# Gated-linear-attention state products split over two PSUM banks, and the per-head state and output steps rescheduled across the engines

A Trainium2 kernel in raw Bass, reviewed for correctness before it was run.

## The reference

~~~python
import jax, jax.numpy as jnp
from jax import lax
import numpy as np
D_MODEL = 2048
BATCH = 1
SEQ = 1024
DEPTH = 1
DEC_BATCH = 1
DEC_SEQ = 64
PAST_LEN = 1024
CHUNK = 64
WINDOW = 128
WIN_CHUNKS = WINDOW // CHUNK
HEAD_DIM = 64
N_Q_HEADS = 16
N_KV_HEADS = 4
GQA_GROUP = N_Q_HEADS // N_KV_HEADS
ATTN_WIDTH = N_Q_HEADS * HEAD_DIM
KV_WIDTH = N_KV_HEADS * HEAD_DIM
GLA_HEADS = 4
GLA_DK = 512
GLA_DV = 1024
GLA_HK = GLA_DK // GLA_HEADS
GLA_HV = GLA_DV // GLA_HEADS
GLA_RANK = 16
GLA_TAU = 16.0
NORM_EPS = 1e-6
IN_SIZES = (ATTN_WIDTH, KV_WIDTH, KV_WIDTH, ATTN_WIDTH,
            GLA_DK, GLA_DK, GLA_DV, GLA_DV, GLA_RANK, D_MODEL, D_MODEL)
IN_COLS = sum(IN_SIZES)
kernel_name = 'hybrid_swa_sink_gla_stream_step'
def rms_norm(x, g):
    xf = x.astype(jnp.float32)
    y = xf * lax.rsqrt(jnp.mean(xf * xf, axis=-1, keepdims=True) + NORM_EPS)
    return (y * g.astype(jnp.float32)).astype(x.dtype)
def split_cols(p):
    idx = []
    acc = 0
    for s in IN_SIZES[:-1]:
        acc += s
        idx.append(acc)
    return jnp.split(p, idx, axis=-1)
def alibi_slopes():
    h = jnp.arange(1, N_Q_HEADS + 1, dtype=jnp.float32)
    return jnp.exp2(-8.0 * h / N_Q_HEADS).reshape(N_KV_HEADS, GQA_GROUP)
def banded_attention(q, k, v, sinks, q_pos, k_pos, k_valid):
    s = jnp.einsum('bnqkgd,bnskd->bnkgqs', q, k).astype(jnp.float32) * (HEAD_DIM ** -0.5)
    dist = jnp.abs(q_pos[:, None] - k_pos[None, :]).astype(jnp.float32)
    s = s - alibi_slopes()[:, :, None, None] * dist
    s = jnp.where(k_valid[None, :, None, None, None, :], s, -jnp.inf)
    sink = sinks.astype(jnp.float32).reshape(N_KV_HEADS, GQA_GROUP)[None, None, :, :, None, None]
    m = jnp.maximum(jnp.max(s, axis=-1, keepdims=True), sink)
    p = jnp.exp(s - m)
    p = p / (jnp.sum(p, axis=-1, keepdims=True) + jnp.exp(sink - m))
    return jnp.einsum('bnkgqs,bnskd->bnqkgd', p.astype(v.dtype), v)
def attn_prompt(q, k, v, sinks):
    B, S = q.shape[:2]
    nc = S // CHUNK
    qb = q.reshape(B, nc, CHUNK, N_KV_HEADS, GQA_GROUP, HEAD_DIM)
    pad = ((0, 0), (WIN_CHUNKS, 0), (0, 0), (0, 0), (0, 0))
    kp = jnp.pad(k.reshape(B, nc, CHUNK, N_KV_HEADS, HEAD_DIM), pad)
    vp = jnp.pad(v.reshape(B, nc, CHUNK, N_KV_HEADS, HEAD_DIM), pad)
    kb = jnp.concatenate([kp[:, j:j + nc] for j in range(WIN_CHUNKS + 1)], axis=2)
    vb = jnp.concatenate([vp[:, j:j + nc] for j in range(WIN_CHUNKS + 1)], axis=2)
    q_pos = WIN_CHUNKS * CHUNK + jnp.arange(CHUNK)
    k_pos = jnp.arange((WIN_CHUNKS + 1) * CHUNK)
    k_valid = (jnp.arange(nc)[:, None] - WIN_CHUNKS + k_pos[None, :] // CHUNK) >= 0
    o = banded_attention(qb, kb, vb, sinks, q_pos, k_pos, k_valid)
    return o.reshape(B, S, ATTN_WIDTH)
def attn_sample(q, k, v, cache_k, cache_v, sinks):
    B, T = q.shape[:2]
    L = cache_k.shape[1]
    k_all = jnp.concatenate([cache_k.astype(k.dtype), k], axis=1)
    v_all = jnp.concatenate([cache_v.astype(v.dtype), v], axis=1)
    q_pos = L + jnp.arange(T)
    k_pos = jnp.arange(L + T)
    k_valid = jnp.ones((1, L + T), dtype=bool)
    o = banded_attention(q[:, None], k_all[:, None], v_all[:, None], sinks, q_pos, k_pos, k_valid)
    return o.reshape(B, T, ATTN_WIDTH), k_all[:, T:], v_all[:, T:]
def gla_block(s0, blk):
    q, k, v, la = blk
    c = q.shape[2]
    b = jnp.cumsum(la, axis=2)
    causal = jnp.tril(jnp.ones((c, c), dtype=bool))[None, None, :, :, None]
    decay = jnp.where(causal, jnp.exp(jnp.minimum(b[:, :, :, None, :] - b[:, :, None, :, :], 0.0)), 0.0)
    scores = jnp.einsum('bhtd,bhsd,bhtsd->bhts', q, k, decay)
    o = jnp.einsum('bhts,bhsv->bhtv', scores, v) + jnp.einsum('bhtd,bhdv->bhtv', q * jnp.exp(b), s0)
    b_end = b[:, :, -1, :]
    s1 = jnp.exp(b_end)[..., None] * s0 + jnp.einsum('bhsd,bhsv->bhdv', k * jnp.exp(b_end[:, :, None, :] - b), v)
    return s1, o
def gla_mix(q, k, v, log_a, state):
    B, T, _ = q.shape
    blk = min(CHUNK, T)
    nb = T // blk
    def to_blocks(a, d):
        return a.astype(jnp.float32).reshape(B, nb, blk, GLA_HEADS, d).transpose(1, 0, 3, 2, 4)
    qb = to_blocks(q, GLA_HK) * (GLA_HK ** -0.5)
    kb = to_blocks(k, GLA_HK)
    vb = to_blocks(v, GLA_HV)
    lb = to_blocks(log_a, GLA_HK)
    if state is None:
        s0 = jnp.zeros((B, GLA_HEADS, GLA_HK, GLA_HV), jnp.float32)
    else:
        s0 = state.astype(jnp.float32)
    s1, ob = lax.scan(gla_block, s0, (qb, kb, vb, lb))
    o = ob.transpose(1, 0, 3, 2, 4).reshape(B, T, GLA_HEADS, GLA_HV)
    return o, s1
def trunk_layer(h, norm_pre, norm_post, w_in, b_gate, attn_sinks, w_forget_up, b_forget,
                gla_norm, w_branch_attn, w_branch_gla, w_out, cache_k, cache_v, state):
    B, T, _ = h.shape
    u = rms_norm(h, norm_pre)
    qa, ka, va, za, qg, kg, vg, zg, lr, ga, gg = split_cols(u @ w_in)
    qa = qa.reshape(B, T, N_KV_HEADS, GQA_GROUP, HEAD_DIM)
    ka = ka.reshape(B, T, N_KV_HEADS, HEAD_DIM)
    va = va.reshape(B, T, N_KV_HEADS, HEAD_DIM)
    if cache_k is None:
        oa = attn_prompt(qa, ka, va, attn_sinks)
        keep = min(WINDOW, T)
        new_k, new_v = ka[:, T - keep:], va[:, T - keep:]
    else:
        oa, new_k, new_v = attn_sample(qa, ka, va, cache_k, cache_v, attn_sinks)
    y_a = (oa * jax.nn.silu(za)) @ w_branch_attn
    log_a = jax.nn.log_sigmoid((lr @ w_forget_up + b_forget).astype(jnp.float32)) / GLA_TAU
    og, new_state = gla_mix(qg, kg, vg, log_a, state)
    og = rms_norm(og.astype(h.dtype), gla_norm).reshape(B, T, GLA_DV)
    y_g = (og * jax.nn.silu(zg)) @ w_branch_gla
    merged = jax.nn.sigmoid(ga + b_gate[:D_MODEL]) * y_a + jax.nn.sigmoid(gg + b_gate[D_MODEL:]) * y_g
    h = h + rms_norm(merged @ w_out, norm_post)
    return h, new_k, new_v, new_state.astype(h.dtype)
def setup_inputs(seed: int = 0) -> dict:
    key = jax.random.key(seed)
    ks = jax.random.split(key, 18)
    f32 = jnp.float32
    L = min(WINDOW, PAST_LEN)
    nrm = lambda k, shape: jax.random.normal(k, shape, f32)
    return {
        'x_prompt': nrm(ks[0], (BATCH, SEQ, D_MODEL)),
        'x_sample': nrm(ks[1], (DEC_BATCH, DEC_SEQ, D_MODEL)),
        'cache_k': nrm(ks[2], (DEPTH, DEC_BATCH, L, N_KV_HEADS, HEAD_DIM)),
        'cache_v': nrm(ks[3], (DEPTH, DEC_BATCH, L, N_KV_HEADS, HEAD_DIM)),
        'state_gla': nrm(ks[4], (DEPTH, DEC_BATCH, GLA_HEADS, GLA_HK, GLA_HV)),
        'norm_pre': 1.0 + 0.05 * nrm(ks[5], (DEPTH, D_MODEL)),
        'norm_post': 1.0 + 0.05 * nrm(ks[6], (DEPTH, D_MODEL)),
        'w_in': nrm(ks[7], (DEPTH, D_MODEL, IN_COLS)) * D_MODEL ** -0.5,
        'b_gate': 0.01 * nrm(ks[8], (DEPTH, 2 * D_MODEL)),
        'attn_sinks': 0.5 * nrm(ks[9], (DEPTH, N_Q_HEADS)),
        'w_forget_up': nrm(ks[10], (DEPTH, GLA_RANK, GLA_DK)) * GLA_RANK ** -0.5,
        'b_forget': 0.1 * nrm(ks[11], (DEPTH, GLA_DK)),
        'gla_norm': 1.0 + 0.05 * nrm(ks[12], (DEPTH, GLA_HV)),
        'w_branch_attn': nrm(ks[13], (DEPTH, ATTN_WIDTH, D_MODEL)) * ATTN_WIDTH ** -0.5,
        'w_branch_gla': nrm(ks[14], (DEPTH, GLA_DV, D_MODEL)) * GLA_DV ** -0.5,
        'w_out': nrm(ks[15], (DEPTH, D_MODEL, D_MODEL)) * D_MODEL ** -0.5,
    }
def reference(x_prompt, x_sample, cache_k, cache_v, state_gla, norm_pre, norm_post, w_in, b_gate,
              attn_sinks, w_forget_up, b_forget, gla_norm, w_branch_attn, w_branch_gla, w_out):
    h_p, h_s = x_prompt, x_sample
    kp_l, vp_l, sp_l, ks_l, vs_l, ss_l = [], [], [], [], [], []
    for l in range(DEPTH):
        w = (norm_pre[l], norm_post[l], w_in[l], b_gate[l], attn_sinks[l], w_forget_up[l],
             b_forget[l], gla_norm[l], w_branch_attn[l], w_branch_gla[l], w_out[l])
        h_p, kp, vp, sp = trunk_layer(h_p, *w, None, None, None)
        h_s, ks, vs, ss = trunk_layer(h_s, *w, cache_k[l], cache_v[l], state_gla[l])
        kp_l.append(kp); vp_l.append(vp); sp_l.append(sp)
        ks_l.append(ks); vs_l.append(vs); ss_l.append(ss)
    return (h_p, h_s, jnp.stack(kp_l), jnp.stack(vp_l), jnp.stack(sp_l),
            jnp.stack(ks_l), jnp.stack(vs_l), jnp.stack(ss_l))
_drawn_inputs = setup_inputs
def setup_inputs(seed=0):
    import zlib
    import numpy as np
    out = dict(_drawn_inputs(seed))
    spreads = {}
    factors = {'b_gate': 8.0, 'attn_sinks': 8.0}
    for name, (base, spread) in spreads.items():
        noise = np.random.default_rng([zlib.crc32(name.encode()), seed]).standard_normal(out[name].shape)
        drawn = base * np.exp(spread * noise) if base else spread * noise
        out[name] = __import__('jax').numpy.asarray(drawn.astype(out[name].dtype))
    for name, factor in factors.items():
        out[name] = (out[name] * factor).astype(out[name].dtype)
    return out
~~~

## The kernel before

This version failed with a data race:

~~~text
PsumBankConflict: PSUM bank conflict (core 0): PE WRITE(bank5) and the earlier PE WRITE(bank5) both use PSUM bank 5, partitions 0-31, and nothing orders them: the earlier instruction is PE instruction #10625 and engine PE is only synchronized with PE instructions through #10581. PSUM collision: two Tensor Engine matmuls from different row tiles (stationary operands at SBUF partitions 0 and 64, tiling mode 64x128) write the same PSUM bank quadrant (partitions 0-127 and 0-127) without ordering. The PE array runs different row tiles of one tiling mode concurrently; on trn2 this is NRT error 1004 (PSUM_COLLISION) at 4 or more fp32 columns per matmul and silently wrong sums at 1-2 columns. Order the two with a semaphore wait, or put them on different banks. (neuron-cc's scheduler fences such pairs, in a pass concourse does not run; Tile serializes the accesses to each PSUM bank.)
Prior Instruction I-24019 :  PE Matmult wait:S[attention_buffers_cleared]>=2 out=[dt.float32@bank5_set:[[512, 128], [1, 256]]] in=[dt.float32@vg_set:[[1024, 64], [1, 256]], dt.float32@kt_tok_set:[[512, 64], [1, 128]]] start_tensor_calc=True stop_tensor_calc=True tile_size=(64, 128) tile_position=(0, 0) 
[cut]
~~~

Parts that the change does not touch are left out, as marked.

~~~python
import concourse.bass as bass
from concourse import mybir
from contextlib import ExitStack
D_MODEL, SEQ, DEC, WINDOW = 2048, 1024, 64, 128
TOKENS = SEQ + DEC
HEADS, KV_HEADS, HEAD_DIM = 16, 4, 64
GROUP = HEADS // KV_HEADS
GLA_HEADS, GLA_DK, GLA_DV, RANK = 4, 128, 256, 16
TAU, EPS = 16.0, 1e-6
CHUNK = 64
P = 128
KT = D_MODEL // P
HK = KT // 2
GA, GAW = 4, TOKENS // 4
GRP = [(0, 364), (364, 362), (726, 362)]
GW = 364
T_Q, T_V, T_ZA, T_K, T_GQ, T_GK, T_GV, T_ZG = 0, 8, 10, 18, 20, 24, 28, 36
XA_SLOTS = 4
FORGET = [(0, 2), (2, 4), (4, 6), (6, 8), (8, 9)]
N_P = 44
MIX_W = 2 * GAW
N_GATE = 32
N_EARLY = 16
MIX_PAIRS = (N_P + N_EARLY) // 2
MIX_GROUPS = (1, 0)
MIX = len(MIX_GROUPS) * MIX_PAIRS
N_Q = 7
MIX_Q = N_Q * MIX
RING = 3
RAW_OF = (0, 5, 1, 2, 4, 3, 1)
HELD_OF = (0, 5, 2, 4, 1, 6, 3)
TURN = MIX_PAIRS
FORGET_AT = TURN + 2
SUMS_AT = 12
HELD_AT = 2
X_FIRST = 5
N_LATE = N_GATE - N_EARLY
SUBS = 4
N_OUT = D_MODEL // P
ROW_LATE, ROW_BRANCH, ROW_OUT = N_P + N_EARLY, N_P + N_GATE, N_P + N_GATE + N_OUT
PASS_GATE = 0
PASS_BRANCH = PASS_GATE + GA * N_LATE
PASS_OUT = PASS_BRANCH + N_OUT
N_IT = SEQ // P + 1
BLOCKS = 8
LEVELS = BLOCKS - 2
N_T = 15
STEPS = 26
MASKED = -1e30
ALONE = 3
WITH_LAST = (5, 5, 3)
JOINED = (19, 21, 25, 23)
LATE = (25,)
def alibi_slope(h):
    return 2.0 ** (-8.0 * (h + 1) / HEADS)
def weave(halves, it):
    if it is None:
        return [([], j) for j in range(halves)]
    joined = JOINED[:max(0, STEPS - halves)]
    groups = []
    for s in range(STEPS):
        if s in joined:
            groups[-1].append(s)
        else:
            groups.append([s])
    return [(sum((g for i, g in enumerate(groups) if i * halves // len(groups) == j), []), j) for j in range(halves)]
def build_trunk(nc, xT, w_tiles, w_lr, w_up, norms, bgate, sinks, gnorm, kT_cache, v_cache, state_in,
                ident_c, dist_c, decay_c, mask_c,
                yT, k_prompt, v_prompt, state_prompt, k_sample, v_old, v_new, state_sample):
    f32, f32r = mybir.dt.float32, mybir.dt.float32r
    ALU = mybir.AluOpType
    ACT = mybir.ActivationFunctionType
    AX = mybir.AxisListType
    p_dram = nc.dram_tensor("p_scratch", [N_P, P, TOKENS], f32).ap()
    g_dram = nc.dram_tensor("gate_scratch", [N_GATE, P, TOKENS], f32).ap()
    o_dram = nc.dram_tensor("o_scratch", [KT, P, TOKENS], f32).ap()
    m_dram = nc.dram_tensor("m_scratch", [KT, P, TOKENS], f32).ap()
    t_dram = nc.dram_tensor("mixed_tokens_scratch", [N_Q, P, HK, GAW], f32).ap()
    la_dram = nc.dram_tensor("la_scratch", [N_IT, P, GLA_HEADS * GLA_DK], f32).ap()
    with ExitStack() as ctx:
        def sb(name, shape, dt=f32, to=None):
            return (to or ctx).enter_context(nc.sbuf_tensor(name, shape, dt))
        def sem(name):
            return ctx.enter_context(nc.semaphore(name))
        w_raw = sb("w_raw", [P, 2, HK, P])
        w_hi = sb("w_hi", [P, 2, HK, P], f32r)
        w_lo = sb("w_lo", [P, 2, HK, P], f32r)
        stage = sb("stage", [P, TOKENS])
# ... lines 89 to 122 left out
        with ExitStack() as ph:
# ... lines 124 to 145 left out
            ob = sb("ob", [P, 8, P], f32, ph)
            vg = sb("vg", [P, GLA_HEADS * GLA_DV], f32, ph)
            ex = sb("ex", [P, 2, 2, BLOCKS, CHUNK], f32, ph)
            ebend = sb("ebend", [P, GLA_HEADS, 2], f32, ph)
# ... lines 150 to 154 left out
            gsc = sb("gsc", [P, GLA_HEADS, 2, CHUNK], f32, ph)
            kt_tok = sb("kt_tok", [P, GLA_HEADS, GLA_DK], f32, ph)
            gmean = sb("gmean", [P, GLA_HEADS], f32, ph)
            groot = sb("groot", [P, GLA_HEADS], f32, ph)
# ... lines 159 to 161 left out
            kw = sb("kw", [P, 2, 2 * P], f32, ph)
            st = sb("st", [P, 2, GLA_HEADS, GLA_DV], f32, ph)
            dist_sb = sb("dist", [P, 2 * P], f32, ph)
        os_ = s8[:].rearrange("p u i k -> p (u i k)").rearrange("p (a v) -> p a v", a=GLA_HEADS)
# ... lines 166 to 214 left out
        bank = [ctx.enter_context(nc.psum_tensor(f"bank{i}", [P, 512], f32)) for i in range(8)]
# ... lines 216 to 306 left out
        s_e = sem("decay_sums_done")
        s_ex = sem("decay_exps_done")
        s_qk = sem("decayed_qk_ready")
        s_gs = sem("gla_scores_done")
# ... lines 311 to 314 left out
        s_ds = sem("state_product_done")
        s_su = sem("state_updated")
        s_var = sem("gla_mean_squares_ready")
        s_gpw = sem("gla_roots_ready")
# ... lines 319 to 349 left out
        B_ORDER = [(h, g, j) for h in range(2) for g in range(3) for j in range(HK // 2)]
        M_ORDER = [(h, g, j) for g in range(3) for h in range(2) for j in range(HK // 2)]
        NX, NB = 0, len(B_ORDER)
        B_LOADS = [0] + [min(2 * j, max(4, j + 1)) for j in range(1, 2 * ALONE)]
        B_SPLITS = [max(0, j - 3) for j in range(2 * ALONE + 1)]
        B_EARLY = B_SPLITS[-1]
        NG = NB // 3
        X_AGAIN = KT // 2
# ... lines 358 to 367 left out
        def sequence(eng, attend):
# ... lines 369 to 371 left out
            with eng.Fori(1, GA - 1) as p:
                attend(2 * p, p, 0, half, fresh=True)
                attend(2 * p + 1, p, half, half, again=p + 1)
            attend(N_IT - 3, GA - 1, 0, WITH_LAST[0], fresh=True)
            attend(N_IT - 2, GA - 1, WITH_LAST[0], WITH_LAST[1])
            attend(N_IT - 1, GA - 1, WITH_LAST[0] + WITH_LAST[1], WITH_LAST[2], nxt=False)
# ... lines 378 to 380 left out
        def _(sp):
# ... lines 382 to 547 left out
            def load_branch(n):
# ... lines 549 to 551 left out
                sp.dma_start(b_slot[n % 4][:, :, 0:w], o_dram.rearrange("k p t -> p k t")[:, k:k + 2, a:a + w]).then_inc(s_y[n % 4], 16)
            def attend(it, p, m0, count, nxt=True, again=None, fresh=False):
                nq = DEC if isinstance(it, int) and it == N_IT - 1 else P
                if it is None:
                    store_gla(N_IT - 1, DEC)
                    sp.dma_start(state_sample.rearrange("h d v -> d h v"), st[:, 1]).then_inc(s_sst, 16)
                for steps, j in weave(SUBS * count, it):
# ... lines 559 to 577 left out
                    for s in steps:
# ... lines 579 to 581 left out
                        if s == 3 and isinstance(it, int) and it == N_IT - 1:
                            sp.wait_ge(s_su, 8 * it)
                            sp.dma_start(state_prompt.rearrange("h d v -> d h v"), st[:, 0]).then_inc(s_sst, 16)
                            sp.wait_ge(s_sst, 16)
# ... lines 586 to 671 left out
            for g in (1, 2):
                def pair(i):
                    for r in range(2):
                        m = 2 * i + r
# ... lines 676 to 683 left out
                def load_last(k):
                    a, w = GRP[2]
                    sp.dma_start(x_last[:, k:k + 4, 0:w], x_view[:, k:k + 4, a:a + w]).then_inc(s_xl, 16)
                pair(0)
                if g == 1:
                    sp.wait_ge(s_mo, 2 * KT)
                load_last(8 * (g - 1))
                with sp.Fori(1, KT // 2 - 1) as i:
                    pair(i)
                load_last(8 * (g - 1) + 4)
                pair(KT // 2 - 1)
            a, w = GRP[2]
            for i in range(KT // 2):
# ... lines 697 to 704 left out
        def _(act):
# ... lines 706 to 800 left out
            def step(s, it, nq, kts, nch):
# ... lines 802 to 821 left out
                                           ACT.Copy)
                    i.then_inc(s_tev, 1)
                if s < 8:
                    u = s
                    act.wait_ge(s_snm, 8 * it + u + 1)
                    ge(act, s_pt, N_T * it + u if u >= 2 else N_T * it)
                    for i in range(2):
                        act.activation(pb[0:nq, u % 2, i, lo:hi], s8[0:nq, u % 2, i, lo:hi], ACT.Exp,
                                       bias=nm[0:nq, u % 2, i:i + 1], scale=HEAD_DIM ** -0.5,
                                       accum_out=rsum[0:nq, u % 2, i:i + 1])
                    act.activation(esink[0:nq, u % 2], snm[0:nq, u % 2], ACT.Exp).then_inc(s_ep, 1)
                if s == 3:
                    act.wait_ge(s_qa, 16 * it + 16)
                    ge(act, s_z2, it)
                    act.activation(th[:, :, 0:nq], qa[:, 10:18, 0:nq], ACT.Tanh, scale=0.5).then_inc(s_tz, 1)
                if s == 7 and first:
                    act.wait_ge(s_bc, 32)
                    act.activation(decay[:], decay_raw, ACT.Copy).then_inc(s_dcy, 1)
                if s == 8:
                    act.wait_ge(s_lac, 16 * it + 16)
                    act.activation(lac_hi[0:nq], lac[0:nq], ACT.Copy).then_inc(s_lch, 1)
                if s in (9, 11, 13, 15):
                    hh = (s - 9) // 2
                    ge(act, s_qk, 4 * it + hh - 1)
                    for c in range(nch):
                        act.wait_ge(s_e, 8 * it + nch * hh + c + 1)
                        act.activation(ex[:, hh % 2, c], bank[c][:, :].rearrange("p (b t) -> p b t", t=CHUNK),
                                       ACT.Exp).then_inc(s_ex, 1)
                if s in (10, 12):
                    half = (s - 10) // 2
                    act.wait_ge(s_pt, N_T * it + (10, 12)[half])
                    act.activation(vg[0:nq, half * 512:half * 512 + 512], bank[2][0:nq, :], ACT.Copy).then_inc(s_tev, 1)
                if s in (11, 13, 15, 17):
                    hh = (s - 11) // 2
                    act.wait_ge(s_pt, N_T * it + (11, 13, 14, 15)[hh])
                    act.activation(kt_tok[0:nq, hh], bank[2][0:nq, 0:GLA_DK], ACT.Copy).then_inc(s_tev, 1)
                if s in (17, 21):
                    pair = (s - 17) // 4
                    act.wait_ge(s_o, 8 * it + 2 * nch * (pair + 1))
                    ps = bank[(3, 0)[pair]][0:nq, :].rearrange("p (i v) -> p i v", i=2)
                    for i in range(2):
                        hh = 2 * pair + i
                        ins = act.activation(sq[0:nq, hh], ps[:, i], ACT.Square, scale=(GLA_DK * GLA_DV) ** -0.5,
                                             accum_out=gmean[0:nq, hh:hh + 1])
                    ins.then_inc(s_oev, 1)
                if s == 23:
                    act.wait_ge(s_gpw, it + 1)
                    for hh in range(GLA_HEADS):
                        ps = bank[(3, 0)[hh // 2]][0:nq, :].rearrange("p (i v) -> p i v", i=2)
                        ins = act.activation(os_[0:nq, hh], ps[:, hh % 2], ACT.Copy, scale=groot[0:nq, hh:hh + 1])
                    ins.then_inc(s_t1, 1)
                if s == 19:
                    act.wait_ge(s_gl, 16 * it + 16)
                    act.wait_ge(s_zs, it + 1)
                    act.activation(th[:, :, 0:nq], gl[:, 16:24, 0:nq], ACT.Tanh, scale=0.5).then_inc(s_tg, 1)
            def remake(p, pieces, unit):
                for j in pieces:
                    slot = j % XA_SLOTS
                    act.wait_ge(s_mg, SUBS * unit + 1 + j // 2)
                    n = X_AGAIN * (p - 1) + j
                    act.wait_ge(s_xa[slot], 16 // XA_SLOTS * (n - slot) + 16)
                    for q in range(2):
                        i = act.activation(uh0[:, 2 * j + q, :], xa_slot[slot][:, q], ACT.Copy, scale=pre(2 * j + q))
                    i.then_inc(s_uhi, 1)
            def gate_tanh(unit, m):
                act.wait_ge(s_gz, unit + 1)
                slot = m % 2
                ge(act, s_gst[slot], 8 * (unit - slot))
                act.activation(stage2[:, slot * GAW:(slot + 1) * GAW], stage[:, slot * GAW:(slot + 1) * GAW], ACT.Tanh,
                               bias=bg_half[:, N_EARLY + m:N_EARLY + m + 1], scale=0.5).then_inc(s_th, 1)
            def hi_branch(n):
                h, g, j = B_ORDER[n]
                k, w = h * HK + 2 * j, GRP[g][1]
                act.wait_ge(s_y[n % 4], 16 * (n // 4) + 16)
                for q in range(2):
                    i = act.activation(bh[g][:, k + q, 0:w], b_slot[n % 4][:, q, 0:w], ACT.Copy)
                i.then_inc(s_bhi, 1)
            def attend(it, p, m0, count, nxt=True, again=None, fresh=False):
                kts, nch, nq = shape_of(it)
                for steps, j in weave(SUBS * count, it):
# ... lines 902 to 955 left out
            for g in (1, 2):
                def pair(i):
                    for r in range(2):
                        tile(g, 2 * i + r, r)
                pair(0)
                with act.Fori(1, KT // 2 - 1) as i:
                    pair(i)
                pair(KT // 2 - 1)
        @block.gpsimd
        def _(pool):
# ... lines 966 to 1006 left out
        def _(dve):
# ... lines 1008 to 1219 left out
            def step(s, it, nq, kts, nch):
# ... lines 1221 to 1268 left out
                if s == 8:
                    dve.wait_ge(s_lch, it + 1)
                    dve.tensor_tensor(lac_lo[0:nq], lac[0:nq], lac_hi[0:nq].bitcast(f32), ALU.subtract).then_inc(s_lcl, 1)
                if s in (10, 12, 14, 16):
                    hh = (s - 10) // 2
                    dve.wait_ge(s_ex, 8 * it + nch * (hh + 1))
                    ge(dve, s_pt, N_T * it + ((0, 0, 11, 13)[hh]))
                    ge(dve, s_o, 8 * it)
                    if hh == 0:
                        dve.wait_ge(s_gl, 16 * it + 16)
                    e = ex[:, hh % 2, 0:nch]
                    q, k = (gl[:, t + hh, 0:nq].rearrange("p (c t) -> p c t", t=CHUNK) for t in (0, 4))
                    wide = [P, nch, LEVELS, CHUNK]
                    dve.tensor_copy(ebend[:, hh, 0:nch].unsqueeze(2), e[:, :, 0, CHUNK - 1:CHUNK])
                    dve.tensor_tensor(qb[:, hh, 0:nch], e[:, :, 0], q, ALU.mult)
                    dve.tensor_tensor(kend[:, hh % 2, 0:nch], e[:, :, 7], k, ALU.mult)
                    dve.tensor_tensor(qe[:, hh % 2, 0:nch], e[:, :, 1:7], q.unsqueeze(2).to_broadcast(wide), ALU.mult)
                    dve.tensor_tensor(ke[:, hh % 2, 0:nch], e[:, :, 1:7], k.unsqueeze(2).to_broadcast(wide), ALU.mult).then_inc(s_qk, 1)
                if s in (11, 13, 15, 17):
                    hh = (s - 11) // 2
                    dve.wait_ge(s_gs, 4 * it + hh + 1)
                    ge(dve, s_gr, 4 * it + hh)
                    if first and hh == 0:
                        dve.wait_ge(s_bc, 32)
                        dve.wait_ge(s_clr, 2)
                    dve.tensor_tensor(tm[0:nq], bank[4][0:nq, 0:7 * CHUNK].rearrange("p (l t) -> p l t", l=7),
                                      mask[0:nq], ALU.mult).then_inc(s_gm, 1)
                    dve.wait_ge(s_gm, 4 * it + hh + 1)
                    dve.tensor_tensor(tm[0:nq, 0:3], tm[0:nq, 0:3], tm[0:nq, 3:6], ALU.add).then_inc(s_gt, 1)
                    dve.wait_ge(s_gt, 8 * it + 2 * hh + 1)
                    dve.tensor_tensor(tm[0:nq, 0:2], tm[0:nq, 0:2], tm[0:nq, 2:7:4], ALU.add).then_inc(s_gt, 1)
                    dve.wait_ge(s_gt, 8 * it + 2 * hh + 2)
                    for c in range(nch):
                        r = slice(c * CHUNK, (c + 1) * CHUNK)
                        ins = dve.tensor_tensor(gsc[r, hh, c], tm[r, 0], tm[r, 1], ALU.add)
                    ins.then_inc(s_gr, 1)
                if s in (13, 15, 17, 19):
                    hh = (s - 13) // 2
                    if final and hh == 0:
                        dve.wait_ge(s_sld, 16)
                    dve.wait_ge(s_ds, 4 * it + hh + 1)
                    if first and hh == 0:
                        dve.wait_ge(s_clr, 2)
                    for c in range(nch):
                        if c == 1:
                            dve.wait_ge(s_su, 8 * it + 2 * hh + 1)
                            dve.wait_ge(s_o, 8 * it + 2 * hh + 1)
                        dve.scalar_tensor_tensor(
                            out=st[:, 1 - c, hh], in0=st[:, c, hh], scalar=ebend[:, hh, c:c + 1],
                            in1=bank[5][:, :].rearrange("p (c v) -> p c v", c=2)[:, c],
                            op0=ALU.mult, op1=ALU.add).then_inc(s_su, 1)
                if s == 19:
                    silu_twice(s_tg, gl[:, 16:24, 0:nq], s_z2)
                if s == 22:
                    dve.wait_ge(s_oev, 2 * it + 2)
                    dve.tensor_scalar(gmean[0:nq], gmean[0:nq], 1.0, EPS, ALU.mult, ALU.add).then_inc(s_var, 1)
                if s == 25:
                    dve.wait_ge(s_ot, it + 1)
                    dve.wait_ge(s_z2, it + 1)
                    dve.wait_ge(s_oast, 16 * it + 16)
                    for vh in range(2):
                        dve.scalar_tensor_tensor(out=ob[:, :, 0:nq].rearrange("p (a b) q -> p a b q", b=2)[:, :, vh],
                                                 in0=zs[:, :, 0:nq].rearrange("p (a b) q -> p a b q", b=2)[:, :, vh],
                                                 scalar=gn_half[:, vh:vh + 1],
                                                 in1=bank[4 + vh][:, :].rearrange("p (a q) -> p a q", a=GLA_HEADS)[:, :, 0:nq],
                                                 op0=ALU.mult, op1=ALU.mult).then_inc(s_og, 1)
            def remake(p, pieces):
                for j in pieces:
                    dve.wait_ge(s_uhi, NX + X_AGAIN * (p - 1) + j + 1)
                    for q in range(2):
                        k = 2 * j + q
                        i = dve.scalar_tensor_tensor(out=ul0[:, k, :], in0=xa_slot[j % XA_SLOTS][:, q], scalar=pre(k),
                                                     in1=uh0[:, k, :].bitcast(f32), op0=ALU.mult, op1=ALU.subtract)
                    i.then_inc(s_ulo, 1)
            def scale_gate(unit, p, m):
                dve.wait_ge(s_mg, SUBS * unit + SUBS)
                ge(dve, s_th, unit - 1)
                if isinstance(unit, int) and unit < 2:
                    dve.wait_ge(s_st, 16 * MIX)
                if not isinstance(unit, int):
                    settle(dve)
                slot = m % 2
                dve.tensor_tensor(stage[:, slot * GAW:(slot + 1) * GAW], bank[6 + slot][:, 0:GAW],
                                  rows[:, p * GAW:(p + 1) * GAW] if isinstance(p, int) else rows[:, bass.ds(p * GAW, GAW)],
                                  ALU.mult).then_inc(s_gz, 1)
            def lo_branch(n):
# ... lines 1355 to 1359 left out
                i.then_inc(s_blo, 1)
            def attend(it, p, m0, count, nxt=True, again=None, fresh=False):
                kts, nch, nq = shape_of(it)
                for steps, j in weave(SUBS * count, it):
# ... lines 1364 to 1507 left out
        def _(pe):
# ... lines 1509 to 1514 left out
            def token_sums(w, ps, sums):
                for i, t, size in blocks(w):
                    ins = pe.matmul(ps[0:size, i:i + 1], sums[:, t:t + size], ones[:, 0:1], start=True, stop=True)
                ins.then_inc(s_ones, 1)
            def spread_roots(n, w, ps):
                pe.wait_ge(s_dg, n + 1)
                for i, t, size in blocks(w):
                    ins = pe.matmul(ps[t // 512][:, t % 512:t % 512 + size], ones[0:size, :], diag[0:size, i, 0:size], start=True, stop=True)
                ins.then_inc(s_spread, 1)
            def split_product(out, hi_w, lo_w, hi_t, lo_t, start, stop):
                for k in range(HK):
                    for i, (wt, ut) in enumerate(((hi_w, hi_t), (hi_w, lo_t), (lo_w, hi_t))):
                        ins = pe.matmul(out[:, 0:GAW], wt[:, k], ut[:, k], start=start and k == 0 and i == 0,
                                        stop=stop and k == HK - 1 and i == 2, skip_group_check=True)
                ins.then_inc(s_mp, 1)
            def lr_products():
# ... lines 1531 to 1537 left out
            def forget_products(b):
# ... lines 1539 to 1544 left out
                for i in range(i1 - i0):
                    t = (i0 + i) * P
                    pe.matmul(bank[4 + i][0:nq, :], lr[:, t:t + nq], wup[:], start=True, stop=True).then_inc(s_lap, 1)
            pe.wait_ge(s_cset, 1)
            for j in range(HK):
                for kh in range(2):
                    pe.wait_ge(s_xa1, 3 * j + kh + 1)
                    for i, t, size in blocks(MIX_W):
                        ins = pe.matmul(bank[7][0:size, i:i + 1], sq_slot[:, kh, t:t + size], ones[:, 0:1],
                                        start=(j, kh, i) == (0, 0, 0), stop=(j, kh) == (HK - 1, 1), skip_group_check=True)
                    ins.then_inc(s_psq, 1)
            for n in range(MIX):
# ... lines 1557 to 1583 left out
                    if n == SUMS_AT and q == 4:
                        spread_roots(1, MIX_W, bank[6:8])
                    if q == 0 and FORGET_AT <= n < FORGET_AT + len(FORGET):
                        forget_products(n - FORGET_AT)
                if n == 0:
                    pe.wait_ge(s_lrlo, 1)
                if n % MIX_PAIRS == 0:
                    lr_products()
            pe.wait_ge(s_labs, len(FORGET))
            pe.wait_ge(s_post, 6 * MIX)
            def step(s, it, nq, kts, nch):
                nk = (P, nq)
                first = isinstance(it, int) and it == 0
                final = isinstance(it, int) and it == N_IT - 1
                if s == 0:
                    pe.wait_ge(s_qa, 16 * it + 16)
                    ge(pe, s_tev, N_T * it)
                    for i in range(2):
                        ins = pe.transpose(bank[2][0:nq, i * P:(i + 1) * P], qa[:, T_V + i, 0:nq], ident[:])
                    ins.then_inc(s_pt, 1)
                    pe.wait_ge(s_kw, 16 * it + (32 if final else 16))
                if 2 <= s < 10:
                    u = s - 2
                    pe.wait_ge(s_pr, 8 * it + u + 1)
                    pe.wait_ge(s_tev, N_T * it + 1 + u)
                    dst = bank[2][:, :].rearrange("p (k i q) -> p k i q", k=2, i=2)
                    for kt in kts:
                        for i in range(2):
                            ins = pe.transpose(dst[0:nk[kt], kt, i, 0:nq], pb[0:nq, u % 2, i, kt * P:kt * P + nk[kt]], ident[0:nq, 0:nq])
                    ins.then_inc(s_pt, 1)
                if s in (0, 2, 4, 6):
                    tile, _ = tiles(s)
                    if s >= 2:
                        pe.wait_ge(s_a, 8 * it + s)
                    else:
                        ge(pe, s_t1, it)
                    c0 = kts[0] * P
                    for i in range(2):
                        for half in range(2):
                            r = slice(half * HEAD_DIM, (half + 1) * HEAD_DIM)
                            ins = pe.matmul(bank[half][0:nq, :].rearrange("p (i k) -> p i k", i=2)[:, i, c0:P + nq],
                                            qa[r, tile + i, 0:nq], kw[r, tile // 4, c0:P + nq], start=True, stop=True)
                            if i == 1:
                                ins.then_inc(s_sc, 1)
                if s in (6, 10):
                    tt = (s - 6) // 4
                    pe.wait_ge(s_tev, N_T * it + 5 + 4 * tt)
                    if tt == 0:
                        ge(pe, s_t1, it)
                        if final:
                            pe.wait_ge(s_vp, 16)
                    else:
                        pe.wait_ge(s_oa, 2 * it + 1)
                    for kt in kts:
                        v = (v_prev, v_cur)[kt]
                        for half in range(2):
                            g = 2 * tt + half
                            ins = pe.matmul(bank[3][half * HEAD_DIM:(half + 1) * HEAD_DIM, :].rearrange("p (j q) -> p j q", j=GROUP)[:, :, 0:nq],
                                            v[0:nk[kt], g * HEAD_DIM:(g + 1) * HEAD_DIM], pT[0:nk[kt], half, kt, :, 0:nq],
                                            start=kt == kts[0], stop=kt == kts[-1])
                            if kt == kts[-1]:
                                ins.then_inc(s_pv, 1)
                if s in (9, 11, 13, 15):
                    hh = (s - 9) // 2
                    if hh == 0:
                        pe.wait_ge(s_lcl, it + 1)
                        if first:
                            pe.wait_ge(s_dcy, 1)
                    d = slice(hh * GLA_DK, (hh + 1) * GLA_DK)
                    if hh == 0:
                        pe.wait_ge(s_a, 8 * it + 8)
                    else:
                        pe.wait_ge(s_ex, 8 * it + nch * hh)
                    for c in range(nch):
                        r = slice(c * CHUNK, (c + 1) * CHUNK)
                        pe.matmul(bank[c][:, :], lac_hi[r, d], decay[r], start=True, stop=False)
                    for c in range(nch):
                        r = slice(c * CHUNK, (c + 1) * CHUNK)
                        pe.matmul(bank[c][:, :], lac_lo[r, d], decay[r], start=False, stop=True).then_inc(s_e, 1)
                if s in (10, 12):
                    half = (s - 10) // 2
                    pe.wait_ge(s_gl, 16 * it + 16)
                    pe.wait_ge(s_tev, N_T * it + (9, 11)[half])
                    for i in range(4):
                        ins = pe.transpose(bank[2][0:nq, i * P:(i + 1) * P], gl[:, 8 + 4 * half + i, 0:nq], ident[:])
                    ins.then_inc(s_pt, 1)
                if s in (11, 13, 15, 17):
                    hh = (s - 11) // 2
                    pe.wait_ge(s_qk, 4 * it + hh + 1)
                    ge(pe, s_gm, 4 * it + hh)
                    if hh == 0:
                        ge(pe, s_og, 2 * it)
                    for l in range(LEVELS + 1):
                        for c in range(nch):
                            r = slice(c * CHUNK, (c + 1) * CHUNK)
                            k, q = (ke[:, hh % 2, c, l], qe[:, hh % 2, c, l]) if l < LEVELS else (gl[:, 4 + hh, r], gl[:, hh, r])
                            ins = pe.matmul(bank[4][r, l * CHUNK:(l + 1) * CHUNK], k, q, start=True, stop=True)
                    ins.then_inc(s_gs, 1)
                    pe.wait_ge(s_tev, N_T * it + (10, 12, 13, 14)[hh])
                    pe.transpose(bank[2][0:nq, 0:GLA_DK], kend[:, hh % 2, 0:nch].rearrange("p c t -> p (c t)"), ident[:]).then_inc(s_pt, 1)
                if s in (13, 15, 17, 19):
                    hh = (s - 13) // 2
                    v = slice(hh * GLA_DV, (hh + 1) * GLA_DV)
                    dst = bank[(3, 0)[hh // 2]][:, :].rearrange("p (i v) -> p i v", i=2)[:, hh % 2]
                    pe.wait_ge(s_tev, N_T * it + (11, 13, 14, 15)[hh])
                    if hh == 0:
                        if final:
                            pe.wait_ge(s_sld, 16)
                        elif first:
                            pe.wait_ge(s_clr, 2)
                        ge(pe, s_og, 2 * it)
                    ge(pe, s_su, 8 * it + nch * hh)
                    for c in range(nch):
                        r = slice(c * CHUNK, (c + 1) * CHUNK)
                        ins = pe.matmul(bank[5][:, c * GLA_DV:(c + 1) * GLA_DV], kt_tok[r, hh], vg[r, v], start=True, stop=True, skip_group_check=True)
                    ins.then_inc(s_ds, 1)
                    pe.wait_ge(s_gr, 4 * it + hh + 1)
                    if hh == 0:
                        pe.wait_ge(s_oa, 2 * it + 2)
                    if hh == 2:
                        pe.wait_ge(s_ex, 8 * it + 4 * nch)
                    pe.matmul(dst[0:nq], gsc[0:nq, hh, 0:nch].rearrange("p c t -> p (c t)"), vg[0:nq, v],
                              start=hh % 2 == 0, stop=False, skip_group_check=True)
                    pe.matmul(dst[0:CHUNK], qb[:, hh, 0], st[:, 0, hh], start=False, stop=True, skip_group_check=True).then_inc(s_o, 1)
                if s in (14, 16, 18, 20) and nch == 2:
                    hh = (s - 14) // 2
                    dst = bank[(3, 0)[hh // 2]][:, :].rearrange("p (i v) -> p i v", i=2)[:, hh % 2]
                    pe.wait_ge(s_su, 8 * it + 2 * hh + 1)
                    pe.matmul(dst[CHUNK:P], qb[:, hh, 1], st[:, 1, hh], start=False, stop=True, skip_group_check=True).then_inc(s_o, 1)
                if s == 24:
                    pe.wait_ge(s_t1, it + 1)
                    pe.wait_ge(s_gm, 4 * it + 4)
                    pe.wait_ge(s_su, 8 * it + 4 * nch)
                    for vh in range(2):
                        dst = bank[4 + vh][:, :].rearrange("p (a q) -> p a q", a=GLA_HEADS)
                        for hh in range(GLA_HEADS):
                            ins = pe.transpose(dst[:, hh, 0:nq], os_[0:nq, hh, vh * P:(vh + 1) * P], ident[0:nq, 0:nq])
                    ins.then_inc(s_ot, 1)
            def attend(it, p, m0, count, nxt=True, again=None, fresh=False):
                kts, nch, nq = shape_of(it)
                for steps, j in weave(SUBS * count, it):
                    start = isinstance(it, int) and (it, j) == (0, 0)
                    if not start:
                        for s in steps:
                            step(s, it, nq, kts, nch)
                    m, h, sub = m0 + j // SUBS, j // 2 % 2, j % 2
                    unit = N_LATE * p + m
                    if sub == 0:
                        pe.wait_ge(s_wlo, 2 * (PASS_GATE + unit) + h + 1)
                    if fresh and j < SUBS:
                        pe.wait_ge(s_ulo, NX + X_AGAIN * (p - 1) + 2 * j + 2)
                    if (h, sub) == (0, 0):
                        ge(pe, s_gz, unit - 1)
                    products(bank[6 + m % 2], h, uh0, ul0, GAW, s_mg, h == 0, h == 1, range(sub * HK // 2, sub * HK // 2 + HK // 2))
                    if start:
                        for s in steps:
                            step(s, it, nq, kts, nch)
            sequence(pe, attend)
            pe.wait_ge(s_og, 2 * N_IT)
            pe.wait_ge(s_su, 8 * (N_IT - 1) + 4)
            def branch(m):
                for h in range(2):
                    pe.wait_ge(s_wlo, 2 * (m + PASS_BRANCH) + h + 1)
                    for g in range(3):
                        if isinstance(m, int):
                            pe.wait_ge(s_blo, 4 * (3 * h + g) + 4)
                        else:
                            pe.wait_ge((s_ya, s_yg)[h], 3 * (m - 1) + g + 1)
                        products(bank[3 * h + g], h, bh[g], bl[g], GRP[g][1], s_mb, True, True)
            branch(0)
            with pe.Fori(1, N_OUT) as m:
                branch(m)
            pe.wait_ge(s_ya, 3 * N_OUT)
            for g in range(3):
                def pair(i):
                    for r in range(2):
                        m = 2 * i + r
# ... lines 1761 to 1763 left out
                        for h in range(2):
# ... lines 1765 to 1768 left out
                            if start and g > 0:
# ... lines 1770 to 1772 left out
                                else:
                                    spread_roots(g + 1, GRP[g - 1][1], bank[6:7])
                pair(0)
                with pe.Fori(1, KT // 2) as i:
                    pair(i)
            pe.wait_ge(s_sqo, 2 * 3 * KT)
            token_sums(GRP[2][1], bank[6], ssqo)
# ... lines 1780 to 1815 left out
def kernel(x_prompt, x_sample, cache_k, cache_v, state_gla, norm_pre, norm_post, w_in, b_gate,
# ... lines 1817 to 1850 left out
    outs = {
        "yT": [D_MODEL, TOKENS], "k_prompt": [2, P, WINDOW], "v_prompt": [2, P, WINDOW],
        "state_prompt": [GLA_HEADS, GLA_DK, GLA_DV], "k_sample": [2, P, WINDOW],
        "v_old": [WINDOW - DEC, 2 * P], "v_new": [2, P, DEC], "state_sample": [GLA_HEADS, GLA_DK, GLA_DV],
    }
    nc = bacc.Bacc("TRN2", target_bir_lowering=False, num_devices=1)
    aps = {n: nc.dram_tensor("in_" + n, a.shape, mybir.dt.from_np(a.dtype), kind="ExternalInput").ap() for n, a in ins.items()}
    aps |= {n: nc.dram_tensor("out_" + n, shape, mybir.dt.float32, kind="ExternalOutput").ap() for n, shape in outs.items()}
# ... lines 1859 to 1868 left out
~~~

## The change

The two 64-token chunks of the state product use different row tiles of the PE array, so the change gives each chunk its own PSUM bank: chunk 0 stays in bank 5 and chunk 1 moves to bank 1. Bank 1 is free only once the last decay exponentials have been read, so the four heads' state products, state updates and outputs move to steps 16 to 20, one head per step. The mean-square read of the first head pair moves from step 17 to step 19. New waits guard bank 1 on both sides, and the list of joined steps is adjusted to the new schedule.

~~~diff
--- before.py
+++ after.py
@@ -48,9 +48,9 @@
 STEPS = 26
 MASKED = -1e30
 ALONE = 3
 WITH_LAST = (5, 5, 3)
-JOINED = (19, 21, 25, 23)
+JOINED = (21, 23, 25, 14)
 LATE = (25,)
 def alibi_slope(h):
     return 2.0 ** (-8.0 * (h + 1) / HEADS)
 def weave(halves, it):
@@ -854,10 +854,10 @@
                 if s in (11, 13, 15, 17):
                     hh = (s - 11) // 2
                     act.wait_ge(s_pt, N_T * it + (11, 13, 14, 15)[hh])
                     act.activation(kt_tok[0:nq, hh], bank[2][0:nq, 0:GLA_DK], ACT.Copy).then_inc(s_tev, 1)
-                if s in (17, 21):
-                    pair = (s - 17) // 4
+                if s in (19, 21):
+                    pair = (s - 19) // 2
                     act.wait_ge(s_o, 8 * it + 2 * nch * (pair + 1))
                     ps = bank[(3, 0)[pair]][0:nq, :].rearrange("p (i v) -> p i v", i=2)
                     for i in range(2):
                         hh = 2 * pair + i
@@ -1301,10 +1301,10 @@
                     for c in range(nch):
                         r = slice(c * CHUNK, (c + 1) * CHUNK)
                         ins = dve.tensor_tensor(gsc[r, hh, c], tm[r, 0], tm[r, 1], ALU.add)
                     ins.then_inc(s_gr, 1)
-                if s in (13, 15, 17, 19):
-                    hh = (s - 13) // 2
+                if s in (16, 17, 18, 19):
+                    hh = s - 16
                     if final and hh == 0:
                         dve.wait_ge(s_sld, 16)
                     dve.wait_ge(s_ds, 4 * it + hh + 1)
                     if first and hh == 0:
@@ -1314,9 +1314,9 @@
                             dve.wait_ge(s_su, 8 * it + 2 * hh + 1)
                             dve.wait_ge(s_o, 8 * it + 2 * hh + 1)
                         dve.scalar_tensor_tensor(
                             out=st[:, 1 - c, hh], in0=st[:, c, hh], scalar=ebend[:, hh, c:c + 1],
-                            in1=bank[5][:, :].rearrange("p (c v) -> p c v", c=2)[:, c],
+                            in1=bank[(5, 1)[c]][:, 0:GLA_DV],
                             op0=ALU.mult, op1=ALU.add).then_inc(s_su, 1)
                 if s == 19:
                     silu_twice(s_tg, gl[:, 16:24, 0:nq], s_z2)
                 if s == 22:
@@ -1616,8 +1616,9 @@
                     if s >= 2:
                         pe.wait_ge(s_a, 8 * it + s)
                     else:
                         ge(pe, s_t1, it)
+                        ge(pe, s_su, 8 * it)
                     c0 = kts[0] * P
                     for i in range(2):
                         for half in range(2):
                             r = slice(half * HEAD_DIM, (half + 1) * HEAD_DIM)
@@ -1680,34 +1681,33 @@
                             ins = pe.matmul(bank[4][r, l * CHUNK:(l + 1) * CHUNK], k, q, start=True, stop=True)
                     ins.then_inc(s_gs, 1)
                     pe.wait_ge(s_tev, N_T * it + (10, 12, 13, 14)[hh])
                     pe.transpose(bank[2][0:nq, 0:GLA_DK], kend[:, hh % 2, 0:nch].rearrange("p c t -> p (c t)"), ident[:]).then_inc(s_pt, 1)
-                if s in (13, 15, 17, 19):
-                    hh = (s - 13) // 2
+                if s in (16, 17, 18, 19):
+                    hh = s - 16
                     v = slice(hh * GLA_DV, (hh + 1) * GLA_DV)
                     dst = bank[(3, 0)[hh // 2]][:, :].rearrange("p (i v) -> p i v", i=2)[:, hh % 2]
                     pe.wait_ge(s_tev, N_T * it + (11, 13, 14, 15)[hh])
                     if hh == 0:
                         if final:
                             pe.wait_ge(s_sld, 16)
                         elif first:
                             pe.wait_ge(s_clr, 2)
+                        pe.wait_ge(s_ex, 8 * it + 4 * nch)
                         ge(pe, s_og, 2 * it)
                     ge(pe, s_su, 8 * it + nch * hh)
                     for c in range(nch):
                         r = slice(c * CHUNK, (c + 1) * CHUNK)
-                        ins = pe.matmul(bank[5][:, c * GLA_DV:(c + 1) * GLA_DV], kt_tok[r, hh], vg[r, v], start=True, stop=True, skip_group_check=True)
+                        ins = pe.matmul(bank[(5, 1)[c]][:, 0:GLA_DV], kt_tok[r, hh], vg[r, v], start=True, stop=True)
                     ins.then_inc(s_ds, 1)
                     pe.wait_ge(s_gr, 4 * it + hh + 1)
                     if hh == 0:
                         pe.wait_ge(s_oa, 2 * it + 2)
-                    if hh == 2:
-                        pe.wait_ge(s_ex, 8 * it + 4 * nch)
                     pe.matmul(dst[0:nq], gsc[0:nq, hh, 0:nch].rearrange("p c t -> p (c t)"), vg[0:nq, v],
                               start=hh % 2 == 0, stop=False, skip_group_check=True)
                     pe.matmul(dst[0:CHUNK], qb[:, hh, 0], st[:, 0, hh], start=False, stop=True, skip_group_check=True).then_inc(s_o, 1)
-                if s in (14, 16, 18, 20) and nch == 2:
-                    hh = (s - 14) // 2
+                if s in (17, 18, 19, 20) and nch == 2:
+                    hh = s - 17
                     dst = bank[(3, 0)[hh // 2]][:, :].rearrange("p (i v) -> p i v", i=2)[:, hh % 2]
                     pe.wait_ge(s_su, 8 * it + 2 * hh + 1)
                     pe.matmul(dst[CHUNK:P], qb[:, hh, 1], st[:, 1, hh], start=False, stop=True, skip_group_check=True).then_inc(s_o, 1)
                 if s == 24:
~~~

## The check

The check is the build for the chip, then a run in the instruction-level simulator with its race detector on. The run must end, and the outputs must be finite and agree with the reference within bounds. The ways it can end:

A. it passes
B. a data race: two accesses to the same memory (SBUF, PSUM or DRAM) that nothing orders, a PSUM bank conflict among them
C. a semaphore race: a wait that different increments can meet, or an increment or clear that is not ordered with a wait and can change what the wait sees
D. deadlock or hang: instructions wait on each other for ever, whether the build finds the cycle, the simulator stops, or the run times out
E. NaN or inf turns up in an output or on the way
F. wrong values: finite, but they differ from the reference by more than the check allows
G. a read of memory that was never written or still holds another tile's data, or an access out of bounds
H. the build refuses the kernel: no space, an operand or instruction that the hardware rules do not allow, or a check of the builder such as low-precision accumulation
I. the chip stops the program with an error

## The review, before the run

**The reported conflict.** The two state products now write `bank[(5, 1)[c]][:, 0:GLA_DV]`. Row tile 0 goes to bank 5 and row tile 64 goes to bank 1, so that pair no longer shares a bank. The decay sums and the scores already keep row tile 0 in bank 0 and row tile 64 in bank 1.

**Bank 1 reuse.**
- Decay exps to state product: `pe.wait_ge(s_ex, 8 * it + 4 * nch)` covers all heads and chunks. It also replaces the deleted `hh == 2` wait for bank 0.
- Head to head: `ge(pe, s_su, 8 * it + nch * hh)` waits for both updates of the previous head.
- Next trip's scores: the new `ge(pe, s_su, 8 * it)` at step 0 covers the last read of bank 1.
- Bank 5 against the step-24 transposes: `s_su` and `s_og` still guard it.

**Operands.** `kt_tok` and `gsc` are held per head, and `vg` holds all heads. `s_tev` thresholds 11, 13, 14 and 15 match the order of the ACT copies. `qb` rewrites wait for `ge(dve, s_o, 8 * it)`.

**Accumulation flags.** `start` falls on heads 0 and 2 only, the first write to bank 3 and bank 0 respectively. Later groups find clear bits in their own columns. This is safe.

**Order of `s_o`.** The old steps 13 to 20 alternated strictly, so head h had counts 2h+1 and 2h+2. The new steps overlap. At one `s`, the block for head `s - 16` runs before the block for head `s - 17`. For nch = 2, PE issues:
- s=16: head 0 chunk 0, count 1
- s=17: head 1 chunk 0, count 2; head 0 chunk 1, count 3
- s=18: head 2 chunk 0, count 4; head 1 chunk 1, count 5
- s=19: head 3 chunk 0, count 6; head 2 chunk 1, count 7
- s=20: head 3 chunk 1, count 8

DVE's chunk-1 update waits for `8 * it + 2 * hh + 1`, that is 1, 3, 5, 7. Each covers its head's chunk-0 read (1, 2, 4, 6) and can be reached, so there is no cycle.

**The place that deserves the least trust** is ACT at step 19: `act.wait_ge(s_o, 8 * it + 2 * nch * (pair + 1))`. For pair 0 this asks for 8·it+4. Count 4 is now head 2 chunk 0, which writes bank 0. Head 1 chunk 1 is count 5, and it still has to write `bank[3][64:128, 256:512]`.

ACT then squares `bank[3][0:nq]` for heads 0 and 1. That overlaps the pending matmul in bank and quadrants, and for head 1 in the very bytes. PE's own `s_su` wait for that matmul is already satisfied, so it issues directly behind the one that releases ACT. The wait should be 5. Moving the read to step 19 does not order it, since engines meet only at semaphores.

The page "PSUM — Partial Sum Buffer" of the Trainium skill says that a TensorE write and a ScalarE read of one bank and quadrant at once raise an error.

**Incidental ordering.** DVE's step 18 does wait for `s_o` 5, so a DVE-to-ACT handoff after it could cover the read. With 32 halves, step 18 falls in half 22 and step 19 in half 23, both inside gate unit 5. The previous unit's gate products end in half 19. A usual placement of `scale_gate` and `gate_tanh` puts no such handoff between the two. Those lines are not shown, which leaves the main doubt. The trips with 20 halves put step 18 in half 15 and step 19 in half 16, a different position in the unit.

**Other trips.** Pair 1 waits for 8, which is complete. In the final trip nch = 1, there are no chunk-1 outputs, and counts 2 and 4 are right.

**Remaining risks.** Numerics and shapes are unchanged. `JOINED` only moves steps between halves, in the same order on every engine.

Chances: A 10%, B 82%, C 2%, D 2%, E 0.5%, F 2%, G 0.5%, H 0.5%, I 0.5%.

Forecast: B

## The result

The version failed with a data race.

~~~text
PsumBankConflict: PSUM bank conflict (core 0): Activation READ(bank3) and the earlier PE WRITE(bank3) both use PSUM bank 3, partitions 64-95, and nothing orders them: the earlier instruction is PE instruction #10744 and engine Activation is only synchronized with PE instructions through #10743. Two engines may not access one 2048-byte PSUM bank within the same 32-partition quadrant at the same time, reads included and whether or not their bytes overlap (here partitions 64-127 on PE and 0-127 on Activation): the bank is one single-ported RAM per partition and the hardware does not arbitrate. On trn2 the NEFF runs to completion and NRT reports TRAINIUM_NC_ERROR_TYPE_PSUM_COLLISION (NRT_EXEC_COMPLETED_WITH_ERR, code 1004), a colliding read can return corrupted data and a colliding Activation or DVE write is mostly dropped; measured for every pairing of a PE write, an Activation read or write and a DVE read or write in one block, clean across quadrants and across banks. Order the two with a semaphore wait, or put them on different banks. (neuron-cc's scheduler fences such pairs, in a pass concourse does not run; Tile serializes the accesses to each PSUM bank.)
Prior Instruction I-24161 :  PE Matmult wait:S[state_updated]>=3 out=[dt.float32@bank3_set+33024:[[512, 64], [1, 256]]] in=[dt.float32@st_set+1280:[[2048, 128], [1, 256]], dt.float32@qb_set+192:[[512, 128], [1, 64]]] start_tensor_calc=False stop_tensor_calc=True tile_size=(128, 64) tile_position=(0, 64)  update:S[gla_output_products_done]++1
Current Instruction I-4052 : ACT Activation wait:S[gla_output_products_done]>=4 out=[dt.float32@pb_set:[[1024, 128], [1, 256]], dt.float32@gmean_set:[[4, 128], [1, 1]]] in=[dt.float32@bank3_set:[[512, 128], [1, 256]], 0, 0.005524271728019903, 0] func=ActivationFunctionType.Square 
~~~

## The repair

A later version passed the same check. Against the failing version:

~~~diff
--- before.py
+++ after.py
@@ -1676,18 +1676,23 @@
                         ge(pe, s_og, 2 * it)
                     for l in range(LEVELS + 1):
                         for c in range(nch):
                             r = slice(c * CHUNK, (c + 1) * CHUNK)
                             k, q = (ke[:, hh % 2, c, l], qe[:, hh % 2, c, l]) if l < LEVELS else (gl[:, 4 + hh, r], gl[:, hh, r])
                             ins = pe.matmul(bank[4][r, l * CHUNK:(l + 1) * CHUNK], k, q, start=True, stop=True)
                     ins.then_inc(s_gs, 1)
                     pe.wait_ge(s_tev, N_T * it + (10, 12, 13, 14)[hh])
                     pe.transpose(bank[2][0:nq, 0:GLA_DK], kend[:, hh % 2, 0:nch].rearrange("p c t -> p (c t)"), ident[:]).then_inc(s_pt, 1)
+                if s in (17, 18, 19, 20) and nch == 2:
+                    hh = s - 17
+                    dst = bank[(3, 0)[hh // 2]][:, :].rearrange("p (i v) -> p i v", i=2)[:, hh % 2]
+                    pe.wait_ge(s_su, 8 * it + 2 * hh + 1)
+                    pe.matmul(dst[CHUNK:P], qb[:, hh, 1], st[:, 1, hh], start=False, stop=True, skip_group_check=True).then_inc(s_o, 1)
                 if s in (16, 17, 18, 19):
                     hh = s - 16
                     v = slice(hh * GLA_DV, (hh + 1) * GLA_DV)
                     dst = bank[(3, 0)[hh // 2]][:, :].rearrange("p (i v) -> p i v", i=2)[:, hh % 2]
                     pe.wait_ge(s_tev, N_T * it + (11, 13, 14, 15)[hh])
                     if hh == 0:
                         if final:
                             pe.wait_ge(s_sld, 16)
                         elif first:
@@ -1699,23 +1704,18 @@
                         r = slice(c * CHUNK, (c + 1) * CHUNK)
                         ins = pe.matmul(bank[(5, 1)[c]][:, 0:GLA_DV], kt_tok[r, hh], vg[r, v], start=True, stop=True)
                     ins.then_inc(s_ds, 1)
                     pe.wait_ge(s_gr, 4 * it + hh + 1)
                     if hh == 0:
                         pe.wait_ge(s_oa, 2 * it + 2)
                     pe.matmul(dst[0:nq], gsc[0:nq, hh, 0:nch].rearrange("p c t -> p (c t)"), vg[0:nq, v],
                               start=hh % 2 == 0, stop=False, skip_group_check=True)
                     pe.matmul(dst[0:CHUNK], qb[:, hh, 0], st[:, 0, hh], start=False, stop=True, skip_group_check=True).then_inc(s_o, 1)
-                if s in (17, 18, 19, 20) and nch == 2:
-                    hh = s - 17
-                    dst = bank[(3, 0)[hh // 2]][:, :].rearrange("p (i v) -> p i v", i=2)[:, hh % 2]
-                    pe.wait_ge(s_su, 8 * it + 2 * hh + 1)
-                    pe.matmul(dst[CHUNK:P], qb[:, hh, 1], st[:, 1, hh], start=False, stop=True, skip_group_check=True).then_inc(s_o, 1)
                 if s == 24:
                     pe.wait_ge(s_t1, it + 1)
                     pe.wait_ge(s_gm, 4 * it + 4)
                     pe.wait_ge(s_su, 8 * it + 4 * nch)
                     for vh in range(2):
                         dst = bank[4 + vh][:, :].rearrange("p (a q) -> p a q", a=GLA_HEADS)
                         for hh in range(GLA_HEADS):
                             ins = pe.transpose(dst[:, hh, 0:nq], os_[0:nq, hh, vh * P:(vh + 1) * P], ident[0:nq, 0:nq])
                     ins.then_inc(s_ot, 1)
~~~

## Which parts matter

Each of these was run through the same check:

- only the part of the repair at lines 1685 to 1685 (from `if s in (16, 17, 18, 19):`) of the failing version: failed with a data race, as before
- only the part of the repair at lines 1708 to 1712 (from `if s in (17, 18, 19, 20) and nch == 2:`) of the failing version: deadlocked ("DeadlockException: Deadlock detected! / simulate(): machine quiescent with 43 timeline(s) still parked — deadlock: /   core 0 I-24153: parked on DeviceAcquire { device: Engine { engine: PE, component: WAIT_STAGE }, role: OTHER, parts: DeviceParts { mask: 65535, mode: 0 } }")

## Why

**The fault.** The change lets the two PE blocks that raise `s_o` overlap inside one step but keeps a count-based wait written for the old order. Under `if s in (16, 17, 18, 19):`, head `s - 16` issues its chunk-0 output. Further down the same step, under `if s in (17, 18, 19, 20) and nch == 2:`, head `s - 17` issues its chunk-1 output. Each adds one to `s_o`.

In the earlier version chunk 0 ran at steps 13, 15, 17 and 19 and chunk 1 at 14, 16, 18 and 20. Count 4 was therefore head 1 chunk 1. With the new steps and nch = 2, the order is:

- s=16: head 0 chunk 0 (1)
- s=17: head 1 chunk 0 (2), head 0 chunk 1 (3)
- s=18: head 2 chunk 0 (4), head 1 chunk 1 (5)
- s=19: head 3 chunk 0 (6), head 2 chunk 1 (7)
- s=20: head 3 chunk 1 (8)

ACT waits `act.wait_ge(s_o, 8 * it + 2 * nch * (pair + 1))`, which is 8·it + 4 for pair 0, then squares bank 3. Count 4 is now a write to bank 0. Head 1 chunk 1 still has to write bank 3, partitions 64–127.

**The message.** `wait:S[state_updated]>=3` is 8·0 + 2·1 + 1, and ACT's `>=4` is 8·0 + 4, so this is trip 0, head 1. `bank3_set+33024` is 64·512 + 256, `st_set+1280` is `st[:, 1, 1]`, and `qb_set+192` is `qb[:, 1, 1]`. The writer is head 1 chunk 1.

ACT is synchronized through #10743, one instruction earlier, which by code order is head 2's chunk-0 matmul. PE's own wait for 3 cannot hold the write back. Head 2's `ge(pe, s_su, 8 * it + nch * hh)` has already asked for 4.

The reported read starts at offset 0 of bank 3, so it is head 0's square: the same bank and quadrants, other bytes. The next square, for head 1, reads the bytes being written.

**The repair.** It moves the chunk-1 block ahead of the chunk-0 block within the step. The order becomes head 0 chunk 0 (1), head 0 chunk 1 (2), head 1 chunk 0 (3), head 1 chunk 1 (4), and so on to 8. ACT's 4 again names the last write to bank 3, and DVE's 1, 3, 5 and 7 again name each head's own chunk 0. This cures the fault, because the wait now covers the write. The repair changes no threshold and no bank.

**The two halves of the move.** Each run alone fails.

- *Insertion alone* leaves the block twice. Step 17 then issues head 0 chunk 1 (2), head 1 chunk 0 (3) and head 0 chunk 1 again (4). ACT is released before head 1 chunk 1 (5). This fits the reported data race; that run's full message is not printed.
- *Deletion alone* leaves four increments per trip. On PE, head 1's output at step 17 brings `s_o` to 2. Head 2's block at step 18 waits for `s_su` 4, and only after that wait comes the matmul that would make `s_o` 3. On DVE, head 1's chunk-0 update makes `s_su` 3, then its chunk-1 update waits for `s_o` 3 before it can make `s_su` 4. PE waits for DVE and DVE for PE. The tool names only an instruction parked at PE's wait stage, so this cycle comes from the counts.

The split over `bank[(5, 1)[c]]`, the new `s_ex` and `s_su` waits and `JOINED` stay as they were in the version that passed, so they are not part of the fault.

**Not settled.** Raising the pair-0 wait to 8·it + 5 where nch = 2, and leaving it at 8·it + 2 where nch = 1, would also cover the write by the same count (not run). Later trips with nch = 2 have the same counts, but the one report printed is for trip 0.

## On a chip

Yes, if the two accesses overlap in time: the page "PSUM — Partial Sum Buffer" of the Trainium skill says that a TensorE write and a ScalarE read of one bank and quadrant at once raise PSUM_COLLISION (status 1004), and that colliding reads mostly get wrong data. By the code, head 1's square could also read its bytes before the chunk-1 product is added, which would give a wrong mean square. No chip run is shown.

## The review in hindsight

The review named the fault and the letter. The deciding step was to write out the `s_o` increments in PE issue order instead of trusting the step numbers. That gave "Count 4 is now head 2 chunk 0, which writes bank 0. Head 1 chunk 1 is count 5", which fits the tool's message: head 1 chunk 1 is the writer, and ACT is synchronized through the PE instruction just before it. It also noted that PE's `s_su` wait was already satisfied, so nothing held the write back.

It tested a way out, a DVE-to-ACT handoff after step 18, and could not rule it out because the lines that place the gate steps are left out. The run shows that no such ordering covered the read on trip 0.

One small gap is the remedy. "The wait should be 5" holds for nch = 2 only; the same expression serves the final trip, where 2 is right, as the review itself says further on. The later repair restored the issue order and kept the wait.

## What to carry to other kernels

When compute instructions of one in-order engine that share one counting semaphore are moved or interleaved, list the increments again in issue order and say which instruction each waited-for count now stands for. A threshold can remain reachable and yet name a different producer. A later step number on the reading engine orders nothing against the writing engine; that takes a semaphore wait whose count covers the write. Check PSUM readers by bank and quadrant as well as by bytes.
